# A change to a kernel

A Trainium2 kernel in raw Bass. Each change is traced through the code before it is run; then its result is given, and at the end why.

## The inputs

From the reference program:

~~~python
D_MODEL = 1024
BATCH = 1
SEQ = 512
DEPTH = 2
CHUNK = 64
HEAD_DIM = 64
NORM_EPS = 1e-6
D_FF = 2816
A_HEADS = 4
A_LEFT_CHUNKS = 8
A_REL_PAST = 128
A_REL_SIZE = CHUNK + A_REL_PAST
B_HEADS = 4
B_CONV = 4
C_Q_HEADS = 8
C_KV_HEADS = 2
C_WINDOW = 128
C_WINDOW_CHUNKS = C_WINDOW // CHUNK
ROPE_THETA = 10000.0
N_BRANCH = 3
N_ADA = 9
A_W = A_HEADS * HEAD_DIM
B_W = B_HEADS * HEAD_DIM
C_QW = C_Q_HEADS * HEAD_DIM
C_KVW = C_KV_HEADS * HEAD_DIM
IN_SIZES = (A_W, A_W, A_W, 3 * B_W, B_W, B_HEADS, B_HEADS, C_QW, C_KVW, C_KVW, N_BRANCH * D_MODEL)
IN_TOTAL = 3 * A_W + 4 * B_W + 2 * B_HEADS + C_QW + 2 * C_KVW + N_BRANCH * D_MODEL
F32 = jnp.float32
kernel_name = 'hybrid_chunk_causal_encoder_block'
_drawn_inputs = setup_inputs
def setup_inputs(seed: int = 0) -> dict:
    key = jax.random.key(seed)
    ks = jax.random.split(key, 24)
    def nrm(k, shape, scale):
        return jax.random.normal(k, shape, jnp.float32) * scale
    def gain(k, shape):
        return 1.0 + 0.05 * jax.random.normal(k, shape, jnp.float32)
    dt = jnp.exp(jax.random.uniform(ks[12], (DEPTH, B_HEADS), jnp.float32, math.log(1e-3), math.log(1e-1)))
    return {
        'x': nrm(ks[0], (BATCH, SEQ, D_MODEL), 1.0),
        'c': nrm(ks[1], (BATCH, D_MODEL), 1.0),
        'ada_w': nrm(ks[2], (DEPTH, D_MODEL, N_ADA * D_MODEL), 0.5 * D_MODEL ** -0.5),
        'ada_b': nrm(ks[3], (DEPTH, N_ADA * D_MODEL), 0.1),
        'ffn1_norm_g': gain(ks[4], (DEPTH, D_MODEL)),
        'ffn1_w_in': nrm(ks[5], (DEPTH, D_MODEL, 2 * D_FF), D_MODEL ** -0.5),
        'ffn1_w_out': nrm(ks[6], (DEPTH, D_FF, D_MODEL), D_FF ** -0.5),
        'mix_norm_g': gain(ks[7], (DEPTH, D_MODEL)),
        'mix_w_in': nrm(ks[8], (DEPTH, D_MODEL, IN_TOTAL), D_MODEL ** -0.5),
        'a_rel_bias': nrm(ks[9], (DEPTH, A_HEADS, A_REL_SIZE), 0.5),
        'b_conv_w': nrm(ks[10], (DEPTH, B_CONV, 3 * B_W), B_CONV ** -0.5),
        'b_a_log': jnp.log(jax.random.uniform(ks[11], (DEPTH, B_HEADS), jnp.float32, 1.0, 16.0)),
        'b_dt_bias': dt + jnp.log(-jnp.expm1(-dt)),
        'b_norm_g': gain(ks[13], (DEPTH, HEAD_DIM)),
        'c_sinks': nrm(ks[14], (DEPTH, C_Q_HEADS), 1.0),
        'w_up_a': nrm(ks[15], (DEPTH, A_W, D_MODEL), A_W ** -0.5),
        'w_up_b': nrm(ks[16], (DEPTH, B_W, D_MODEL), B_W ** -0.5),
        'w_up_c': nrm(ks[17], (DEPTH, C_QW, D_MODEL), C_QW ** -0.5),
        'mix_w_out': nrm(ks[18], (DEPTH, D_MODEL, D_MODEL), D_MODEL ** -0.5),
        'ffn2_norm_g': gain(ks[19], (DEPTH, D_MODEL)),
        'ffn2_w_in': nrm(ks[20], (DEPTH, D_MODEL, 2 * D_FF), D_MODEL ** -0.5),
        'ffn2_w_out': nrm(ks[21], (DEPTH, D_FF, D_MODEL), D_FF ** -0.5),
        'final_norm_g': gain(ks[22], (D_MODEL,)),
    }
def setup_inputs(seed=0):
    import zlib
    import numpy as np
    out = dict(_drawn_inputs(seed))
    spreads = {}
    factors = {'ffn1_norm_g': 5.019,
     'mix_norm_g': 3.318,
     'a_rel_bias': 3.478,
     'b_norm_g': 6.765,
     'c_sinks': 46.651,
     'ffn2_norm_g': 5.062}
    for name, (base, spread) in spreads.items():
        noise = np.random.default_rng([zlib.crc32(name.encode()), seed]).standard_normal(out[name].shape)
        drawn = base * np.exp(spread * noise) if base else spread * noise
        out[name] = jnp.asarray(drawn.astype(out[name].dtype))
    for name, factor in factors.items():
        out[name] = (out[name] * factor).astype(out[name].dtype)
    return out
~~~

## The kernel

This version passes the check below. Parts that the changes do not touch are left out, as marked.

~~~python
from contextlib import ExitStack
import numpy as np
import concourse.bass as bass
from concourse import mybir
F32 = mybir.dt.float32
F32R = mybir.dt.float32r
ALU = mybir.AluOpType
ACT = mybir.ActivationFunctionType
AX = mybir.AxisListType
P = 128
D_MODEL, SEQ, DEPTH = 1024, 512, 2
CHUNK, HEAD = 64, 64
# ... lines 13 to 16 left out
NCH = SEQ // CHUNK
# ... lines 18 to 33 left out
QUARTERS_IN_TURN = ((0, 0), (1, 1), (0, 1), (1, 0))
ACROSS = ((slice(0, 64), slice(64, 128)), (slice(64, 128), slice(0, 64)))
PAIRS = TT // 2
# ... lines 37 to 44 stand in the diff
    return g % 2 if g < 17 else (0 if g in (18, 23) else 7)
class Signal:
    def __init__(self, sem, per_layer, credit=0):
        self.sem, self.per_layer, self.credit = sem, per_layer, credit
    def at(self, layer, n):
        return layer * self.per_layer + (n + self.credit)
def encoder_kernel(nc, a, out):
    ctx = ExitStack()
    with ctx:
        base = [16512]
        def place(name, shape, dt, at=None):
            size = 4 * int(np.prod(shape[1:]))
            size = (size + 31) // 32 * 32
            off = base[0] if at is None else at
            if at is None:
                base[0] += size
            return nc.alloc_sbuf_tensor_at(name, shape, dt, offset=off)
        A0 = base[0]
# ... lines 63 to 87 left out
        pick = place("pick", [P, 2 * HALF], F32)
# ... lines 89 to 93 left out
        ident_c = place("ident_c", [P, CHUNK], F32)
        ident_q = place("ident_q", [P, HALF], F32)
        level_mask = place("level_mask", [P, LEVELS, CHUNK], F32)
# ... lines 97 to 117 left out
        sq_h = place("sq_h", [P, 2, SEQ], F32R, A0 + 49152)
        sq_l = place("sq_l", [P, 2, SEQ], F32R, A0 + 53248)
        h32 = place("h32", [P, 2, SEQ], F32, A0 + 57344)
        silu_s = place("silu_s", [P, 2, SEQ], F32, A0 + 61440)
        hh = place("hh", [P, KMAX, SEQ], F32R, A0)
        hl = place("hl", [P, KMAX, SEQ], F32R, A0 + KMAX * 2048)
        t_buf = place("t_buf", [P, 4, SEQ], F32, A0 + 49152)
        ada0 = place("ada0", [P, ADA_LOTS, KD, 4, CHUNK], F32, A0)
        oh = place("oh", [P, KD, SEQ], F32R, A0)
        ol = place("ol", [P, KD, SEQ], F32R, A0 + 16384)
        W0 = A0 + 32768
# ... lines 129 to 132 left out
        wT = place("wT", [P, 2, SEQ], F32, A0)
        k_dec = place("k_dec", [P, TT, 4, HEAD], F32, A0 + 8192)
        st = place("st", [P, NCH + 1, 2, HEAD], F32, A0 + 12288)
        v_beta = place("v_beta", [P, 2, 4, HEAD], F32, A0 + 17408)
        Tm = place("Tm", [P, 8, CHUNK], F32, A0 + 26624)
        Um = place("Um", [P, 8, CHUNK], F32, A0 + 28672)
        Ym = [None] + [place(f"Ym{v}", [P, 8, CHUNK], F32, at)
                       for v, at in enumerate((A0 + 30720, A0 + 4096, A0 + 6144, W0 + 28672, W0 + 30720), 1)]
        cT = place("cT", [P, 8, CHUNK], F32, A0 + 20480)
        eg = place("eg", [P, 2, SEQ], F32, A0 + 12288)
        bb = place("bb", [P, 2 * 8 * CHUNK], F32, A0)
        pc = place("pc", [P, 6, SEQ], F32, W0)
        tails = [RAW0 + j * KMAX * 512 + 4096 for j in range(4)] + [WH0 + j * KMAX * 512 + 4096 for j in range(4)]
# ... lines 146 to 151 stand in the diff
        v_win = sq[:, 0, :].rearrange("p (t n) -> p t n", t=TT)
        v_off = sq[:, 1, 0:(TT - 1) * P].rearrange("p (t n) -> p t n", t=TT - 1)
# ... lines 154 to 157 left out
        PS = ctx.enter_context(nc.psum_tensor("PS", [P, 8, SEQ], F32))
# ... lines 159 to 162 left out
        def sig(name, per_layer=0, credit=0):
            return Signal(ctx.enter_context(nc.semaphore(name)), per_layer, credit)
# ... lines 165 to 236 left out
        db_done = sig("db_done", 2)
# ... lines 238 to 242 left out
        mask_step = sig("mask_step", 2)
        lt_done = sig("lt_done", 2)
# ... lines 245 to 251 stand in the diff
        z_mm = sig("z_mm", 10)
        uw_mm = sig("uw_mm", 2)
# ... lines 254 to 290 left out
        mg_used = sig("mg_used", 8, 2)
        mh_done = sig("mh_done", 8)
        ml_done = sig("ml_done", 8)
# ... lines 294 to 303 stand in the diff
            return (hh, hl) if s == 2 else (uh, ul)
        def out_index(l, sub, half, d):
            return (0, 16, 24)[sub] + (8 * half if sub != 1 else 0) + d
        @block.sync
        def _(e):
# ... lines 309 to 325 left out
            for l in range(DEPTH):
                def ffn(first, name):
                    m0 = first // RAW
                    for half, F in enumerate(F_HALF):
                        start = l == 0 and first == 0 and half == 0
                        if start:
                            for j in range(4):
                                if j < 2:
                                    ada_lot(j)
                                elif j == 2:
                                    for lot in range(2, ADA_LOTS):
                                        if lot == 4:
                                            e.dma_start(cond[:, :], a["c"].broadcast_to([P, KD * P]))\
# ... lines 339 to 341 left out
                        elif half == 0:
                            for j in range(4):
                                load(l, m0, j, a[name + "_in"][l * 44 + j], KD)
                        norms = 0 if half or start else norm_index(l, first // SUB) + 1
# ... lines 346 to 378 left out
        def _(e):
            e.wait_ge(arrived[3].sem, 16)
            for t, src in ((tri, "tri"), (same_chunk, "same_chunk"), (tri_c, "tri_c"), (later_c, "later_c"), (ident_c, "ident_c"),
# ... lines 382 to 397 left out
            def spread_rows(l):
                e.wait_ge(rows_done.sem, rows_done.at(l, 2))
                for c in range(2):
                    for dst, r in ((g_rows, slice(0, 4)), (b_rows, slice(32, 36))):
# ... lines 402 to 406 left out
                for c in range(2):
                    half = slice(64 * c, 64 * c + 64)
                    for dst, src, there in ((gb[half, :], g_rows[c:c + 1].rearrange("c t s j -> c (t s j)"), gb_in),
                                            (bb[half, :], b_rows[c:c + 1].rearrange("c t s j -> c (t s j)"), bb_in)):
                        e.dma_start(dst, src.broadcast_to([64, 16 * CHUNK])).then_inc(there.sem, 16)
# ... lines 412 to 428 left out
        def _(e):
            def unit(l, n, j, K, bank, xh, xl, waits=None, ks=None, used=False):
# ... lines 431 to 484 left out
            def first_units(l, n, banks, s):
# ... lines 486 to 500 left out
                for k in range(KD):
                    for h in range(4):
                        c0 = k * P + HALF * h
# ... lines 504 to 561 left out
            def mixing(l):
# ... lines 563 to 569 left out
                def gates(quarters):
                    for _ in range(quarters):
# ... lines 572 to 574 left out
                        if part == 0:
                            if g == 18:
                                e.wait_ge(exp_done.sem, exp_done.at(l, TT - 1))
                            elif g == 23:
# ... lines 579 to 591 left out
                for m in range(3, 9):
# ... lines 593 to 601 left out
                    if m == 7:
                        e.wait_ge(tables_in.sem, 16 * 10)
                        e.wait_ge(ab_copied.sem, ab_copied.at(l, 1))
                        for t in range(TT):
                            for g in range(4):
                                c0 = t * P + 32 * g
                                mm = e.matmul(PS[32 * g:32 * g + 32, 6, 8 * t:8 * t + 8], ab_T[:, c0:c0 + 32],
# ... lines 609 to 611 left out
                for i in range(4):
                    proj(9 + i)
                    if i == 1:
                        e.wait_ge(ab_v.sem, ab_v.at(l, 4))
                        e.wait_ge(ab_a.sem, ab_a.at(l, 5))
                        for t in range(TT):
                            for r, c, table in ((slice(0, 4), 0, tri), (slice(32, 36), 16, ident)):
# ... lines 619 to 635 left out
                halves = (slice(0, 64), slice(64, 128))
                def key_products(q):
                    if q:
                        e.wait_ge(qe_done.sem, qe_done.at(l, q))
                    for x2 in range(2):
                        for tp in range(2):
                            for pair in range(2):
                                for par, c in QUARTERS_IN_TURN:
                                    r = halves[par]
                                    c0 = (2 * q + tp) * P + c * CHUNK
                                    o0 = (4 * x2 + 2 * tp + pair) * CHUNK
                                    mm = e.matmul(PS[halves[c], 2 + par, o0:o0 + CHUNK], bp[r, 2 + pair, c0:c0 + CHUNK],
                                                  bp[r, (2 if x2 == 0 else 0) + pair, c0:c0 + CHUNK],
# ... lines 649 to 656 left out
                def squares(bank, lhs, rhs):
                    for ts in range(8):
                        for h in range(2):
                            r, o = halves[h], halves[h if rhs is None else 1 - h]
# ... lines 661 to 683 stand in the diff
                    if n >= 1:
                        e.wait_ge(st_done.sem, st_done.at(l, n))
                    settle()
                    for s in HALVES_IN_TURN:
                        par, pair = s // 2, s % 2
                        r = slice(64 * par, 64 * par + 64)
# ... lines 690 to 692 left out
                def values_to_state(n):
                    t, pb = n // 2, 64 * (n % 2)
                    bank, c0 = (2 + n % 2, 2 * P) if n < NCH // 2 else (4 + n % 2, 0)
                    e.wait_ge(vnew_done.sem, vnew_done.at(l, n + 1))
                    settle()
                    for s in HALVES_IN_TURN:
                        par, pair = s // 2, s % 2
                        mm = e.matmul(PS[64 * par:64 * par + 64, bank, c0 + pair * HEAD:c0 + (pair + 1) * HEAD],
# ... lines 701 to 713 left out
                for q in range(PAIRS):
                    if q:
                        gates(2)
                    for lv in range(LEVELS):
                        g = LEVELS * q + lv
                        e.wait_ge(ct_done.sem, ct_done.at(l, g + 1))
                        if lv == 0:
                            if q:
                                e.wait_ge(uw_done.sem, uw_done.at(l, q))
                            else:
                                e.wait_ge(rows_done.sem, rows_done.at(l, 2))
                            squares(7, cT, None).then_inc(y_mm.sem, 1)
                        else:
                            e.wait_ge(tm_done.sem, tm_done.at(l, 5 * q + lv))
                            left_products(lv).then_inc(y_mm.sem, 1)
                            if q and lv <= NCH // 2:
                                if lv == 1:
                                    e.wait_ge(st_zero.sem, st_zero.at(l, 1))
                                state_to_values(lv - 1)
# ... lines 733 to 735 left out
                        if lv == 0 and q:
                            by_token(2 * q)
# ... lines 738 to 751 stand in the diff
                    squares(5, Um, vb)
                    for tp in range(2):
                        for pair in range(2):
                            for c, par in QUARTERS_IN_TURN:
                                r, ts = halves[1 - c], 4 * tp + 2 * par + pair
                                mm = e.matmul(PS[halves[par], 6 + c, (2 * tp + pair) * CHUNK:(2 * tp + pair + 1) * CHUNK],
                                              kb[r, ts, :], Um[r, ts, :], start=True, stop=True)
# ... lines 759 to 770 left out
                for t in range(TT):
                    for pair in range(2):
                        o0 = (TT * pair + t) * CHUNK
                        for c, par in QUARTERS_IN_TURN:
                            ts = 2 * par + pair
                            mm = e.matmul(PS[halves[par], 6 + c, o0:o0 + CHUNK], u_val[halves[c], t, ts, :],
                                          intra[halves[c], t, ts, :], start=False, stop=True, skip_group_check=True)
# ... lines 778 to 823 left out
                for t in range(TT):
                    if t == TT - 1:
                        gates(6)
                    else:
# ... lines 828 to 831 left out
                        elif t == 1:
# ... lines 833 to 936 left out
        def steps(e, l, first, count, K, nxt, split, use, to_norm=False, deferred=None):
# ... lines 938 to 965 left out
        def _(e):
            def split(l, m0, i, j, K):
                e.wait_ge(arrived[j].sem, l * (16 * UNITS // RAW) + 16 * i + 16 * (m0 + 1))
                e.wait_ge(unit_done.sem, l * UNITS + 4 * i + (4 * m0 + j + 1))
                e.activation(wh[:, j % 2, 0:K * P], raw[:, j, 0:K * P], ACT.Copy).then_inc(hi_ready.sem, 1)
# ... lines 971 to 984 left out
            def norm(l, s, n):
# ... lines 986 to 989 left out
                e.activation(h32[:, 1, :], PS[:, 6, :], ACT.Copy).then_inc(rstd_kept.sem, 1)
# ... lines 991 to 1000 left out
            def ffn(l, s, first, last):
                base_f = 22 * (s // 2)
                for half, F in enumerate(F_HALF):
                    f0 = base_f + F_HALF[0] * half
                    def use_in(i, j):
# ... lines 1006 to 1015 left out
                        else:
                            e.wait_ge(h_done.sem, f + 3)
                            dst = hh[:, bass.ds(2 * i + j // 2, 1), :].rearrange("p a n -> p (a n)")
                            e.activation(dst, h32[:, j // 2, :], ACT.Copy).then_inc(hh_done.sem, 1)
# ... lines 1020 to 1033 left out
                    steps(e, l, first, 8, F, None if half == 1 and last_norm else KD, split, use_out,
                          half == 1 and not last_norm)
                    first += 8
            def mixing(l):
# ... lines 1038 to 1040 left out
                def project(m, dst, bank):
# ... lines 1042 to 1048 left out
                    e.activation(dst, PS[:, bank, :], ACT.Silu if m in (6, 7) else ACT.Copy).then_inc(in_done.sem, 1)
                def projected_a(i):
                    multiplied(l, MIX + M_A + i)
                    e.activation(pc[:, i, :], PS[:, 7, :], ACT.Copy).then_inc(in_done.sem, 1)
# ... lines 1053 to 1055 left out
                def gate_step(g):
# ... lines 1057 to 1063 left out
                    e.activation(hold[:, :], PS[:, gate_bank(g), :], ACT.Copy).then_inc(in_done.sem, 1)
# ... lines 1065 to 1079 left out
                def decays(q):
                    e.wait_ge(diff_done.sem, diff_done.at(l, q + 1))
                    if q:
                        e.wait_ge(lt_done.sem, lt_done.at(l, q))
                        e.wait_ge(qe_done.sem, qe_done.at(l, q))
                    e.activation(dcy[:, :, :], lT[q][:, :, :], ACT.Exp).then_inc(decay_done.sem, 1)
                for m in range(14):
                    project(m, bp[:, m, :] if m < M_C else ct[m - M_C][:, :], m % 4)
                    if m == 6:
                        e.wait_ge(ab_mm.sem, ab_mm.at(l, 1))
                        e.activation(ab_T[:, :], PS[:, 6, :], ACT.Copy).then_inc(ab_copied.sem, 1)
# ... lines 1091 to 1109 left out
                    if m == 10:
                        e.wait_ge(rows_mm.sem, rows_mm.at(l, 1))
                        for r in (slice(0, 4), slice(32, 36)):
                            e.activation(ab_T[r, :], PS[r, 7, :], ACT.Copy).then_inc(rows_done.sem, 1)
# ... lines 1114 to 1118 left out
                e.activation(eg[:, :, :], eg[:, :, :], ACT.Exp).then_inc(eg_done.sem, 1)
                for q in range(PAIRS):
                    for lv in range(LEVELS):
# ... lines 1122 to 1128 stand in the diff
                        if lv == 3 and q + 1 < PAIRS:
                            decays(q + 1)
                    e.wait_ge(uw_mm.sem, uw_mm.at(l, q + 1))
                    e.activation(u_val[:, 2 * q:2 * q + 2, :, :].rearrange("p t s n -> p (t s n)"), PS[:, 5, :], ACT.Copy)
                    for c in range(2):
                        by_chunk = wT[:, :, 2 * P * q:2 * P * (q + 1)].rearrange("p a (t c n) -> p c t a n", t=2, c=2)
                        last = e.activation(by_chunk[:, c, :, :, :], PS[:, 6 + c, 0:4 * CHUNK]
                                            .rearrange("p (t a n) -> p t a n", t=2, a=2), ACT.Copy)
                    last.then_inc(uw_done.sem, 1)
# ... lines 1138 to 1140 left out
                for c in range(2):
                    by_chunk = bp[:, 4:6, :].rearrange("p a n -> p (a n)").rearrange("p (u c n) -> p c u n", c=2, n=CHUNK)
                    last = e.activation(by_chunk[:, c, :, :], PS[:, 6 + c, :].rearrange("p (u n) -> p u n", n=CHUNK), ACT.Copy)
                last.then_inc(o_done.sem, 1)
# ... lines 1145 to 1156 left out
                e.activation(v_win, PS[:, 6, :].rearrange("p (t n) -> p t n", t=TT), ACT.Copy)
                e.activation(v_off, PS[:, 3, 0:(TT - 1) * P].rearrange("p (t n) -> p t n", t=TT - 1), ACT.Copy)\
                    .then_inc(vt_done.sem, 1)
                def normalised_hi(i):
                    e.wait_ge(on_step.sem, on_step.at(l, 3 * (i + 1)))
                    e.activation(oh[:, 2 + i, :], bp[:, 4 + i, :], ACT.Copy).then_inc(ob_hi.sem, 1)
                def probs_T(n, banks, dst):
                    e.wait_ge(pt_mm.sem, pt_mm.at(l, n + 1))
                    e.activation(dst, banks, ACT.Copy).then_inc(pt_done.sem, 1)
                for t in range(TT):
                    cols = slice((t % 2) * P, (t % 2 + 1) * P)
# ... lines 1168 to 1181 left out
                    elif t == 2:
# ... lines 1183 to 1186 left out
                    elif t == TT - 1:
# ... lines 1188 to 1196 left out
                    e.activation(oh[:, 4:8, t * P:(t + 1) * P], PS[:, 6, :].rearrange("p (a n) -> p a n", a=4),
                                 ACT.Copy).then_inc(o_hi.sem, 1)
# ... lines 1199 to 1205 left out
                e.activation(v_tok[:, :, :].rearrange("p t (y n) -> p y t n", y=2),
                             PS[:, 4:6, :].rearrange("p y (t n) -> p y t n", t=TT), ACT.Copy).then_inc(vt_done.sem, 1)
                n = TT
                for t in range(TT):
                    w = (t + 1) * P
                    e.wait_ge(negmax_done.sem, negmax_done.at(l, 4 + t + 1))
                    for h in range(4):
                        sh = sco[:, 2 * h:2 * h + 2, :].rearrange("p a n -> p (a n)")
                        last = e.activation(sh[:, 0:w], sh[:, 0:w], ACT.Exp, bias=mx[:, 16 + h:17 + h],
                                            accum_out=mx[:, 32 + h:33 + h])
                    last.then_inc(exp_done.sem, 1)
# ... lines 1217 to 1225 left out
                    e.activation(oh[:, 0:2, t * P:(t + 1) * P], PS[:, 6, 0:256].rearrange("p (a n) -> p a n", a=2),
                                 ACT.Copy).then_inc(o_hi.sem, 1)
                def sigmoids(d):
                    e.wait_ge(gate_back[d % 2].sem, gate_back[d % 2].at(l, 48 * (d // 2 + 1)))
                    for b in range(3):
                        last = e.activation(g_in[d % 2][b][:, :], g_in[d % 2][b][:, :], ACT.Sigmoid)
                    last.then_inc(sig_done.sem, 1)
# ... lines 1233 to 1235 left out
                for d in range(KD):
# ... lines 1237 to 1243 left out
                    e.activation(uh[:, d, :], up_m[:, 3 + d % 2, :], ACT.Copy).then_inc(mh_done.sem, 1)
# ... lines 1245 to 1290 left out
        def _(e):
# ... lines 1292 to 1306 left out
            def scaled_lo(l, s, d):
                e.wait_ge(yh_done.sem, 8 * norm_index(l, s) + d + 1)
                yh, yl = scaled_rows(s)
                STT(out=yl[:, d, :], in0=x[:, d, :], scalar=scale_eff[:, d:d + 1], in1=yh[:, d, :],
                    op0=ALU.mult, op1=ALU.subtract).then_inc(yl_done.sem, 1)
# ... lines 1312 to 1323 left out
            def norm(l, s, n):
# ... lines 1325 to 1337 left out
                for k in range(KD):
                    e.wait_ge(uh_done.sem, uh_done.at(l, 8 * s + k + 1))
                    STT(out=ul[:, k, :], in0=t_buf[:, k % 4, :], scalar=mod[:, k:k + 1], in1=uh[:, k, :],
                        op0=ALU.add, op1=ALU.subtract).then_inc(ul_done.sem, 1)
# ... lines 1342 to 1369 left out
            def residual(l, s, half, d, bank):
                STT(out=x[:, d, :], in0=PS[:, bank, :], scalar=gate_eff[:, d:d + 1], in1=x[:, d, :],
                    op0=ALU.mult, op1=ALU.add).then_inc(x_done.sem, 1)
            def ffn(l, s, first, last):
                base_f = 22 * (s // 2)
                for half, F in enumerate(F_HALF):
                    f0 = base_f + F_HALF[0] * half
                    def use_in(i, j):
# ... lines 1378 to 1380 left out
                        multiplied(l, first + j, i)
# ... lines 1382 to 1392 left out
                        TTo(hl[:, slot, :].rearrange("p a n -> p (a n)"), h32[:, j // 2, :],
                            hh[:, slot, :].rearrange("p a n -> p (a n)"), ALU.subtract).then_inc(hl_done.sem, 1)
# ... lines 1395 to 1397 left out
                        elif half == 0:
                            ada_next(l, i + ADA_MAIN // 2, j // 2)
                    apart = half == 0 and (l, s) != (0, 0)
                    n = first
                    steps(e, l, first, 2 * F, KD, F, split, use_in, False,
                          (lambda: times_root(l, n, (0, 2), (silu_s[:, 0, :], h32[:, 0, :]))) if apart else None)
                    first += 2 * F
# ... lines 1405 to 1410 left out
                    def use_out(i, j):
                        multiplied(l, first + j, i)
# ... lines 1413 to 1419 left out
                        elif s == 2 and half == 0 and j % 2:
                            ada_next(l, i + (ADA_MAIN // 2 + 6), j // 2)
                    steps(e, l, first, 8, F, None if half == 1 and not to_norm else KD, split, use_out, to_norm)
                    first += 8
            def mixing(l):
                def ahead(n):
                    split(l, (n + 2) // 4, 0, (n + 2) % 4, KD)
                def ab_decay():
# ... lines 1428 to 1431 left out
                    STT(out=by_t(0), in0=by_t(192), scalar=-1.0,
                        in1=sc[:, 224:228].unsqueeze(1).broadcast_to([P, TT, 4]), op0=ALU.mult, op1=ALU.mult)\
# ... lines 1434 to 1439 left out
                by_s = lambda m: m.unsqueeze(1).broadcast_to([P, 8, CHUNK])
                pair_of = lambda m, q: m[:, 512 * q:512 * q + 512].rearrange("p (s n) -> p s n", s=8)
                def differences(q):
                    e.wait_ge(gb_in.sem, gb_in.at(l, 32))
                    TTo(lT[q][:, :, :], pair_of(gb, q), sc[:, 128 + 8 * q:136 + 8 * q].unsqueeze(2)
                        .broadcast_to([P, 8, CHUNK]), ALU.subtract).then_inc(diff_step.sem, 1)
                    e.wait_ge(diff_step.sem, diff_step.at(l, q + 1))
                    TTo(lT[q][:, :, :], lT[q][:, :, :], by_s(later_c[:, :]), ALU.add).then_inc(diff_done.sem, 1)
# ... lines 1448 to 1454 stand in the diff
                        ab_decay()
                    if m == 11:
# ... lines 1457 to 1459 left out
                        TTo(sc[:, 208:224], sc[:, 144:160], sc[:, 128:144], ALU.subtract).then_inc(ab_v.sem, 1)
# ... lines 1461 to 1472 left out
                    elif m >= 8:
                        ahead(MIX + m)
                    if 8 <= m <= 11:
# ... lines 1476 to 1480 left out
                        TTo(sq_l[:, i % 2, :], sq[:, i % 2, :], sq_h[:, i % 2, :], ALU.subtract).then_inc(l2_lo.sem, 1)
# ... lines 1482 to 1492 left out
                    if m == 6:
                        TTo(a_bias[:, :, :], a_bias[:, :, :], a_mask[:, :].unsqueeze(1).broadcast_to([P, 4, 2 * P]),
                            ALU.add).then_inc(bias_masked.sem, 1)
                    if m == 7:
                        for lv in range(1, LEVELS):
                            e.memset(Ym[lv][:, :, :], 0.0)
                    if m == 7:
# ... lines 1500 to 1502 left out
                        TTo(by_t(64), sc[:, 32:64].rearrange("p (t s) -> p t s", t=TT)[:, :, 0:4],
                            small[:, 0:4].unsqueeze(1).broadcast_to([P, TT, 4]), ALU.add).then_inc(ab_v.sem, 1)
# ... lines 1505 to 1508 left out
                slots = lambda v: v.rearrange("p (b a) n -> p b a n", a=2)
                ps8 = lambda b: PS[:, b, :].rearrange("p (s n) -> p s n", s=8)
                tiles = lambda v: v[:, :, :].rearrange("p (t s) n -> p t s n", t=2)
                def per_head(c, r=slice(0, P)):
                    return sc[r, c:c + 4].rearrange("p (b a) -> p b a", a=2).unsqueeze(3)\
                        .broadcast_to([r.stop - r.start, 2, 2, HEAD])
                def products(q, x2, dst, factor):
                    for par in range(2):
                        last = TTo(dst[:, :, 2 * par:2 * par + 2, :],
                                   PS[:, 2 + par, 256 * x2:256 * x2 + 256].rearrange("p (t a n) -> p t a n", t=2, a=2),
                                   factor[:, :, 2 * par:2 * par + 2, :], ALU.mult)
                    return last
                def within(q):
                    e.wait_ge(kk_mm.sem, kk_mm.at(l, q + 1))
                    products(q, 1, intra[:, 2 * q:2 * q + 2, :, :], tiles(dcy)).then_inc(mask_step.sem, 1)
# ... lines 1524 to 1530 stand in the diff
                        e.wait_ge(eg_done.sem, eg_done.at(l, 1))
                        e.tensor_copy(egl[:, :, :], eg[:, :, CHUNK - 1::CHUNK])
                    v = bp[:, 0:2, 2 * P * q:2 * P * (q + 1)]
                    TTo(v, v, eg[:, :, 2 * P * q:2 * P * (q + 1)], ALU.mult).then_inc(qe_done.sem, 1)
                def tokens(t):
# ... lines 1536 to 1538 left out
                    for r, o in ACROSS:
                        TTo(slots(v_beta[o, tp, :, :]), heads(PS[r, 4, 256:512]), per_head(16 + 4 * t, r), ALU.mult)
                        TTo(slots(k_beta[o, tp, :, :]), heads(PS[r, 4, 0:256]), per_head(192 + 4 * t, r), ALU.mult)
                    TTo(slots(k_dec[:, t, :, :]), heads(PS[:, 4, 0:256]), per_head(160 + 4 * t), ALU.mult)\
# ... lines 1543 to 1549 left out
                def new_values(n):
                    t, pb = n // 2, 64 * (n % 2)
                    e.wait_ge(ws_mm.sem, ws_mm.at(l, n + 1))
                    for par in range(2):
                        v = u_val[pb:pb + 64, t, 2 * par:2 * par + 2, :]
                        last = TTo(v, v, PS[pb:pb + 64, 2 + par, 0:2 * HEAD].rearrange("p (a n) -> p a n", a=2),
                                   ALU.subtract)
                    last.then_inc(vnew_done.sem, 1)
                def new_state(n):
                    bank, c0 = (2 + n % 2, 2 * P) if n < NCH // 2 else (4 + n % 2, 0)
# ... lines 1560 to 1562 left out
                    for pair in range(2):
                        last = STT(out=st[:, n + 1, pair, :], in0=st[:, n, pair, :], scalar=egl[:, pair, n:n + 1],
                                   in1=PS[:, bank, c0 + pair * HEAD:c0 + (pair + 1) * HEAD], op0=ALU.mult, op1=ALU.add)
                    last.then_inc(st_done.sem, 1)
                betas(0)
                lower(0)
                for q in range(PAIRS):
# ... lines 1570 to 1572 left out
                    e.wait_ge(lt_done.sem, lt_done.at(l, q + 1))
                    def blocks(lv):
                        g = LEVELS * q + lv
# ... lines 1576 to 1591 stand in the diff
                    for lv in range(LEVELS):
                        g = LEVELS * q + lv
                        early = q and lv == 0
                        if early:
                            ahead(MIX + gate_unit(GATE_AT[g]))
# ... lines 1597 to 1602 stand in the diff
                            blocks(lv + 1)
                        if GATE_AT[g] is not None and not early:
                            ahead(MIX + gate_unit(GATE_AT[g]))
                        if lv == LEVELS - 1 and q + 1 < PAIRS:
                            lower(q + 1)
# ... lines 1608 to 1618 stand in the diff
                            new_state(lv - 1)
                        if lv < 2:
                            tokens(2 * q + lv)
# ... lines 1622 to 1638 left out
                for i in range(2):
                    e.wait_ge(on_hi.sem, on_hi.at(l, i + 1))
                    e.wait_ge(on_sq.sem, on_sq.at(l, i + 1))
                    TTo(sq_l[:, i, :], sq[:, i, :], sq_h[:, i, :], ALU.subtract).then_inc(on_lo.sem, 1)
# ... lines 1643 to 1654 left out
                def normalised_lo(i):
                    e.wait_ge(ob_hi.sem, ob_hi.at(l, i + 1))
                    TTo(ol[:, 2 + i, :], bp[:, 4 + i, :], oh[:, 2 + i, :], ALU.subtract).then_inc(ob_lo.sem, 1)
                def score_maxima_c(t):
                    e.wait_ge(s_mm.sem, s_mm.at(l, t + 1))
                    scores = PS[:, 2 * (t % 2):2 * (t % 2) + 2, :].rearrange("p b (c n) -> p (b c) n", c=4)
                    if t == 0:
                        STT(out=sco[:, :, 0:P], in0=scores, scalar=HEAD ** -0.5,
                            in1=c_mask[:, :].unsqueeze(1).broadcast_to([P, 8, P]),
# ... lines 1664 to 1672 left out
                    TTo(mx[:, 24:32], small[:, 16:24], mx[:, 8:16], ALU.subtract).then_inc(s_step.sem, 1)
                def probs_c(t):
                    cols = slice((t % 2) * P, (t % 2 + 1) * P)
# ... lines 1676 to 1680 left out
                    TTo(sco[:, :, cols], sco[:, :, cols], mx[:, 56:64].unsqueeze(2).broadcast_to([P, 8, P]), ALU.mult)\
                        .then_inc(prob_done.sem, 1)
                def output_lo_c(t):
                    e.wait_ge(o_hi.sem, o_hi.at(l, t + 1))
                    TTo(ol[:, 4:8, t * P:(t + 1) * P], PS[:, 6, :].rearrange("p (a n) -> p a n", a=4),
                        oh[:, 4:8, t * P:(t + 1) * P], ALU.subtract).then_inc(o_lo.sem, 1)
# ... lines 1687 to 1726 left out
                def output_lo_a(t):
                    e.wait_ge(o_hi.sem, o_hi.at(l, 4 + t + 1))
                    TTo(ol[:, 0:2, t * P:(t + 1) * P], PS[:, 6, 0:256].rearrange("p (a n) -> p a n", a=2),
                        oh[:, 0:2, t * P:(t + 1) * P], ALU.subtract).then_inc(o_lo.sem, 1)
# ... lines 1731 to 1739 left out
                def merged_lo(d):
                    e.wait_ge(mh_done.sem, mh_done.at(l, d + 1))
                    TTo(ul[:, d, :], up_m[:, 3 + d % 2, :], uh[:, d, :], ALU.subtract).then_inc(ml_done.sem, 1)
                for d in range(KD):
# ... lines 1744 to 1747 left out
                    for b in (2, 1):
                        e.wait_ge(up_part.sem, up_part.at(l, 2 * d + 3 - b))
                        last = TTo(up_m[:, b, :], g_in[d % 2][b][:, :], PS[:, 3 * (d % 2) + b, :], ALU.mult)
                    last.then_inc(mg_part.sem, 1)
# ... lines 1752 to 1798 left out
            def first_lo(k):
                e.wait_ge(uh_done.sem, k + 1)
                e.wait_ge(t_done.sem, k + 1)
                TTo(ul[:, k, :], first_t[k % 4], uh[:, k, :], ALU.subtract).then_inc(ul_done.sem, 1)
# ... lines 1803 to 1838 left out
def _layout(i):
# ... lines 1840 to 1845 left out
    first = i["ada_w"][0, :, 0:2 * D_MODEL].reshape(KD, P, 2, KD, 4, HALF)
# ... lines 1847 to 1917 left out
~~~

## The check

Each version is built for the chip and then run in the instruction-level simulator with its race detector on. The run must end, and the outputs must be finite and agree with the reference within bounds. A version can fail by a data race, a semaphore race, a deadlock, NaN or inf, wrong values, a read of memory that it has not written, or a refusal by the build. The simulator fills memory that was never written with NaN and refuses most reads of bytes that still belong to an earlier tile.

## Change 1, to the kernel above

~~~diff
--- before.py
+++ after.py
@@ -37,8 +37,12 @@
 GATES_Y = (1, 1, 1, 1, 2, 1, 1, 1, 1, 1, 2, 1)
 GATE_AT = (0, 1, 2, 3, 4, None, 5, 6, 7, 8, 9, 10)
 LEVELS = 6
+ACROSS_SLOTS, OWN_SLOTS = range(0, 6), range(6, 8)
+FIRST_SLOTS, LATE_SLOTS = range(0, 4), range(4, 8)
+U_STEPS = 2 * LEVELS - 2
 PT_AT = (1, 1, 0, 1)
 HALF = CHUNK // 2
+OWN_AT = 2 * HALF
 def gate_unit(g):
     return 14 + g if g < 17 else M_A + 6 + g - 17
 def gate_bank(g):
@@ -146,6 +150,7 @@
         ct = [place(f"ct{j}", [P, SEQ], F32, tails[j]) for j in range(6)]
         g_in = [[place(f"g_in{q}{b}", [P, SEQ], F32, tails[3 * q + b]) for b in range(3)] for q in range(2)]
         xn = [place(f"xn{d}", [P, SEQ], F32, tails[d]) for d in range(KD)]
+        own_half = place("own_half", [P, 2, CHUNK], F32, A0 + 22528)
         lT = [place("lT0", [P, 8, CHUNK], F32, A0 + 24576), place("lT1", [P, 8, CHUNK], F32, tails[6])]
         dcy = place("dcy", [P, 8, CHUNK], F32, tails[7])
         v_tok = place("v_tok", [P, TT, 2 * P], F32, W0 + 12288)
@@ -245,7 +250,7 @@
         tok_done = sig("tok_done", 4)
         qe_done = sig("qe_done", 2)
         ct_done = sig("ct_done", 12)
-        u_done = sig("u_done", 12)
+        u_done = sig("u_done", 2 * U_STEPS)
         tm_done = sig("tm_done", 10)
         y_mm = sig("y_mm", 12)
         y_done = sig("y_done", 10)
@@ -294,10 +299,14 @@
         out_ready = sig("out_ready")
         out_done = [sig(f"out_done{j}") for j in range(2)]
         block = ctx.enter_context(nc.Block())
-        def half_columns(m, lv, which):
-            return m[:, :, :].rearrange("p s (b two w) -> p (s b) two w", two=2, w=2 ** lv)[:, :, which, :]
-        def half_bank(bank, lv):
-            return PS[:, bank, 0:8 * HALF].rearrange("p (b w) -> p b w", w=2 ** lv)
+        def half_columns(m, lv, which, slots=range(8)):
+            return m[:, slots[0]:slots[-1] + 1, :].rearrange("p s (b two w) -> p (s b) two w", two=2, w=2 ** lv)[:, :, which, :]
+        def half_bank(bank, lv, slots=range(8), at=0):
+            return PS[:, bank, at + slots[0] * HALF:at + (slots[-1] + 1) * HALF].rearrange("p (b w) -> p b w", w=2 ** lv)
+        def u_made(q, lv, late=False):
+            return U_STEPS * q + (2 * lv + late if 0 < lv < LEVELS - 1 else U_STEPS if lv else 1)
+        def u_ready(q, lv):
+            return u_made(q, lv - 1, lv > 1)
         def norm_index(l, s):
             return 3 * l + s - 1
         def scaled_rows(s):
@@ -661,23 +670,42 @@
                             mm = e.matmul(PS[o, bank, ts * CHUNK:(ts + 1) * CHUNK], lhs[r, ts, :],
                                           ident_c[r, :] if rhs is None else rhs[r, ts, :], start=True, stop=True)
                     return mm
-                def half_square(bank, lhs, rhs, lv, which, ts, h, across):
+                def half_square(bank, lhs, rhs, lv, which, ts, h, across, at=0):
                     r, o = halves[h], halves[1 - h if across else h]
                     v = rhs[r, ts, :].rearrange("p (b two w) -> p b two w", two=2, w=2 ** lv)[:, :, which, :]
-                    return e.matmul(PS[o, bank, ts * HALF:(ts + 1) * HALF].rearrange("p (b w) -> p b w", w=2 ** lv),
+                    c0 = at + ts * HALF
+                    return e.matmul(PS[o, bank, c0:c0 + HALF].rearrange("p (b w) -> p b w", w=2 ** lv),
                                     lhs[r, ts, :], v, start=True, stop=True)
+                def update_u(lv, ts, h, late=False):
+                    return half_square(7 if late else 6, Ym[lv], Um, lv, 1, ts, h, False, 8 * HALF if late else 0)
+                def left(lv, ts, h):
+                    across = ts in ACROSS_SLOTS
+                    return half_square(5 if across else 7, cT, Tm, lv, 0, ts, h, across, 0 if across else OWN_AT)
+                def update_t(lv, ts, h):
+                    across = ts in ACROSS_SLOTS
+                    return half_square(7 if across else 6, Um, Ym[lv], lv, 0, ts, h, across, 0 if across else OWN_AT)
                 def left_products(lv):
-                    for ts in range(8):
+                    late = LATE_SLOTS if lv > 1 else ()
+                    for n in range(6):
                         for h in range(2):
-                            mm = half_square(5, cT, Tm, lv, 0, ts, h, True)
+                            mm = left(lv, ACROSS_SLOTS[n], h)
+                        for h in range(2):
+                            if n < 2:
+                                mm = left(lv, OWN_SLOTS[n], h)
+                            elif n - 2 < len(late):
+                                mm = update_u(lv - 1, late[n - 2], h, True)
                     return mm
                 def updates(lv):
-                    for ts in range(8):
+                    if lv == LEVELS - 1:
+                        for ts in range(8):
+                            for h in range(2):
+                                mm = update_u(lv, ts, h)
+                        return mm
+                    for n in range(6):
                         for h in range(2):
-                            mm = half_square(6, Ym[lv], Um, lv, 1, ts, h, False)
-                        if lv < LEVELS - 1:
-                            for h in range(2):
-                                mm = half_square(7, Um, Ym[lv], lv, 0, ts, h, True)
+                            mm = update_t(lv, ACROSS_SLOTS[n], h)
+                        for h in range(2):
+                            mm = update_t(lv, OWN_SLOTS[n], h) if n < 2 else update_u(lv, FIRST_SLOTS[n - 2], h)
                     return mm
                 def state_to_values(n):
                     pb = 64 * (n % 2)
@@ -738,14 +766,14 @@
                         gates(GATES_Y[g])
                         if lv > 0:
                             e.wait_ge(y_done.sem, y_done.at(l, 5 * q + lv))
-                            e.wait_ge(u_done.sem, u_done.at(l, g))
+                            e.wait_ge(u_done.sem, u_done.at(l, u_ready(q, lv)))
                             updates(lv).then_inc(z_mm.sem, 1)
                             if q and lv <= NCH // 2:
                                 values_to_state(lv - 1)
                         gates(2)
                         if lv == 0:
                             by_token(2 * q + 1)
-                    e.wait_ge(u_done.sem, u_done.at(l, LEVELS * (q + 1)))
+                    e.wait_ge(u_done.sem, u_done.at(l, u_made(q, LEVELS - 1)))
                     e.wait_ge(tok_done.sem, tok_done.at(l, 2 * (q + 1)))
                     vb = v_beta[:, :, :, :].rearrange("p t s n -> p (t s) n")
                     kb = k_beta[:, :, :, :].rearrange("p t s n -> p (t s) n")
@@ -1122,7 +1150,8 @@
                         g = LEVELS * q + lv
                         if lv >= 1:
                             e.wait_ge(y_mm.sem, y_mm.at(l, g + 1))
-                            e.activation(half_columns(Ym[lv], lv, 0), half_bank(5, lv), ACT.Copy)\
+                            e.activation(half_columns(Ym[lv], lv, 0, ACROSS_SLOTS), half_bank(5, lv, ACROSS_SLOTS), ACT.Copy)
+                            e.activation(half_columns(Ym[lv], lv, 0, OWN_SLOTS), half_bank(7, lv, OWN_SLOTS, OWN_AT), ACT.Copy)\
                                 .then_inc(y_done.sem, 1)
                         if GATE_AT[g] is not None:
                             gate_step(GATE_AT[g])
@@ -1448,7 +1477,9 @@
                 def betas(q):
                     e.wait_ge(decay_done.sem, decay_done.at(l, q + 1))
                     e.wait_ge(bb_in.sem, bb_in.at(l, 32))
-                    TTo(lT[q][:, :, :], dcy[:, :, :], pair_of(bb, q), ALU.mult).then_inc(db_done.sem, 1)
+                    own = slice(OWN_SLOTS[0], OWN_SLOTS[-1] + 1)
+                    TTo(lT[q][:, 0:own.start, :], dcy[:, 0:own.start, :], pair_of(bb, q)[:, 0:own.start, :], ALU.mult)
+                    TTo(own_half[:, :, :], dcy[:, own, :], pair_of(bb, q)[:, own, :], ALU.mult).then_inc(db_done.sem, 1)
                 times_root(l, MIX, (0, 1), (bp[:, 0, :], bp[:, 1, :]))
                 for m in range(14):
                     if m == 9:
@@ -1524,7 +1555,14 @@
                 def lower(q):
                     e.wait_ge(kk_mm.sem, kk_mm.at(l, q + 1))
                     e.wait_ge(db_done.sem, db_done.at(l, q + 1))
-                    products(q, 0, tiles(lT[q]), tiles(lT[q])).then_inc(lt_done.sem, 1)
+                    by_pair = lambda v: v.rearrange("p (a n) -> p a n", a=2)
+                    low = tiles(lT[q])[:, :, 0:2, :]
+                    TTo(low, PS[:, 2, 0:256].rearrange("p (t a n) -> p t a n", t=2, a=2), low, ALU.mult)
+                    TTo(lT[q][:, 2:4, :], by_pair(PS[:, 3, 0:128]), lT[q][:, 2:4, :], ALU.mult)
+                    own = slice(OWN_SLOTS[0], OWN_SLOTS[-1] + 1)
+                    for r, o in ACROSS:
+                        last = TTo(lT[q][o, own, :], by_pair(PS[r, 3, 128:256]), own_half[r, :, :], ALU.mult)
+                    last.then_inc(lt_done.sem, 1)
                 def decayed_q(q):
                     e.wait_ge(kk_mm.sem, kk_mm.at(l, q + 1))
                     if q == 0:
@@ -1576,16 +1614,22 @@
                         if g >= 1:
                             e.wait_ge(y_mm.sem, y_mm.at(l, g))
                         if lv == 1:
-                            e.wait_ge(u_done.sem, u_done.at(l, LEVELS * q + 1))
+                            e.wait_ge(u_done.sem, u_done.at(l, u_made(q, 0)))
                         TTo(cT[:, :, :], lT[q][:, :, :], by_s(level_mask[:, lv, :]), ALU.mult).then_inc(ct_done.sem, 1)
                     blocks(0)
                     e.wait_ge(ct_done.sem, ct_done.at(l, LEVELS * q + 1))
                     if q:
                         e.wait_ge(uw_mm.sem, uw_mm.at(l, q))
+                    n_across, n_own = len(ACROSS_SLOTS), len(OWN_SLOTS)
                     for r, o in ACROSS:
-                        last = TTo(Um[o, :, :], ident_c[r, :].unsqueeze(1).broadcast_to([64, 8, CHUNK]), cT[r, :, :],
-                                   ALU.subtract)
-                    last.then_inc(u_done.sem, 1)
+                        TTo(Um[o, 0:n_across, :], ident_c[r, :].unsqueeze(1).broadcast_to([64, n_across, CHUNK]),
+                            cT[r, 0:n_across, :], ALU.subtract)
+                    TTo(Um[:, n_across:, :], ident_c[:, :].unsqueeze(1).broadcast_to([P, n_own, CHUNK]), cT[:, n_across:, :],
+                        ALU.subtract).then_inc(u_done.sem, 1)
+                    def subtract_u(lv, slots, late=False):
+                        second = half_columns(Um, lv, 1, slots)
+                        bank = half_bank(7, lv, slots, 8 * HALF) if late else half_bank(6, lv, slots)
+                        TTo(second, second, bank, ALU.subtract).then_inc(u_done.sem, 1)
                     if q == 0:
                         within(0)
                         decayed_q(0)
@@ -1597,6 +1641,10 @@
                         if lv == 0:
                             e.wait_ge(y_mm.sem, y_mm.at(l, g + 1))
                             TTo(Tm[:, :, :], by_s(ident_c[:, :]), ps8(7), ALU.subtract).then_inc(tm_done.sem, 1)
+                        if lv > 1:
+                            e.wait_ge(y_mm.sem, y_mm.at(l, g + 1))
+                            e.wait_ge(u_done.sem, u_done.at(l, u_made(q, lv - 1)))
+                            subtract_u(lv - 1, LATE_SLOTS, True)
                         if q and 1 <= lv <= NCH // 2:
                             new_values(lv - 1)
                         if lv < LEVELS - 1:
@@ -1608,11 +1656,12 @@
                         if lv >= 1:
                             e.wait_ge(z_mm.sem, z_mm.at(l, 5 * q + lv))
                             if lv < LEVELS - 1:
-                                first = half_columns(Tm, lv, 0)
-                                TTo(first, first, half_bank(7, lv), ALU.subtract).then_inc(tm_done.sem, 1)
-                            e.wait_ge(u_done.sem, u_done.at(l, g))
-                            second = half_columns(Um, lv, 1)
-                            TTo(second, second, half_bank(6, lv), ALU.subtract).then_inc(u_done.sem, 1)
+                                first = half_columns(Tm, lv, 0, OWN_SLOTS)
+                                TTo(first, first, half_bank(6, lv, OWN_SLOTS, OWN_AT), ALU.subtract)
+                                first = half_columns(Tm, lv, 0, ACROSS_SLOTS)
+                                TTo(first, first, half_bank(7, lv, ACROSS_SLOTS), ALU.subtract).then_inc(tm_done.sem, 1)
+                            e.wait_ge(u_done.sem, u_done.at(l, u_ready(q, lv)))
+                            subtract_u(lv, FIRST_SLOTS if lv < LEVELS - 1 else range(8))
                         if q and 1 <= lv <= NCH // 2:
                             if lv == 1:
                                 e.wait_ge(st_zero.sem, st_zero.at(l, 1))
~~~

### Trace

1. Hunks in order.
- Constants: `ACROSS_SLOTS` 0..5, `OWN_SLOTS` 6..7, `FIRST_SLOTS` 0..3, `LATE_SLOTS` 4..7, `U_STEPS` = 10, `OWN_AT` = 64.
- New SBUF tensor `own_half` at A0+22528.
- `u_done` goes from 12 to 20 per layer.
- `half_columns` takes slots, `half_bank` takes slots and an offset; `u_made` and `u_ready` are new.
- TensorE: `left_products` writes banks 5 and 7, `updates` banks 6 and 7.
- TensorE: two `u_done` waits are renumbered.
- ScalarE: the `Ym` copy becomes two copies, from banks 5 and 7.
- VectorE: `betas` splits into `lT` slots 0..5 and `own_half`.
- VectorE: `lower` becomes four products.
- VectorE: `blocks` wait renumbered, `Um` start split, `subtract_u` new.
- VectorE: a late `subtract_u` for `lv > 1`.
- VectorE: the `Tm` update splits; `subtract_u` replaces the `Um` update.

2. Space. `own_half` is 2·64·4 = 512 bytes, 22528..23040. `cT` ends at 20480+2048 = 22528, `v_beta` at 19456, and `lT0` starts at 24576. The placement of `k_beta` is left out. `betas(q)` writes `own_half` before `lower(q)` reads it, behind `db_done` on that write. The site of `betas(1)` is left out. No printed tensor of this phase overlaps.

3. Counts of `u_done`, q = 0. The increments in order: the `Um` start gives 1, first lv1 gives 2, late lv1 (issued at lv2) 3, first lv2 4, late 5, first lv3 6, late 7, first lv4 8, late lv4 (at lv5) 9, all of lv5 10. `u_made(0,0)` = 1, `u_made(0,1)` = 2, `u_made(0,4,True)` = 9, `u_made(0,5)` = 10. `u_ready`: lv1 → 1, lv2 → 3, lv5 → 9. For q = 1 everything adds 10, total 20. Can a wait close a cycle? TensorE's `updates(2)` needs 3, which VectorE gives after `y_mm >= g+1`, raised by `left_products(2)` earlier in TensorE's program. Each wait points backward.

4. PSUM columns, fp32, `HALF` = 32. `left` across: bank 5, 0..192. `left` own: bank 7, 64+6·32 = 256..320. Late `update_u`: bank 7, 256+4·32 = 384..512, the bank's end. `update_t` across: bank 7, 0..192; own: bank 6, 256..320. First `update_u`: bank 6, 0..128, and 0..256 at lv5. The `half_bank` readers use the same offsets. Every matmul has `start=True, stop=True`, so each overwrites its columns and only clears bits elsewhere.

5. Values. For slots 6..7 `lower` writes `lT[q][o]` from `PS[r, 3, 128:256]` (tp 1, par 1, so ts 6, 7) times `own_half[r]`, so these slots are stored with halves swapped. Then `cT` is swapped, `squares(7, cT, None)` writes half h from half h, so `Tm` is swapped, and `Um` takes `cT` without crossing: chunk c lands on half 1−c, as for the across slots. `left` and `update_t` without crossing keep `Ym` at 1−c and `Tm` swapped. The late `Um` update of lv−1 reads `Um` slots 4..7, unchanged since `u_ready(q, lv-1)`, which `updates(lv-1)` already waited for. The arithmetic agrees if `level_mask` is equal on both halves; its table is left out.

6. Row tiles on TensorE. The Trainium skill, PSUM — Partial Sum Buffer, states that different row tiles must not write one bank at once and that collisions go by bank × quadrant. In `left_products`, h = 0 and h = 1 across write bank 5 on partitions 64..127 and 0..63; the own pair writes bank 7 on 0..63 and 64..127. Neighbours differ in bank or quadrant. In bank 7 every `left_products` matmul has r = o; bank 5 always has o = 1−r. `updates` keeps the same rule: bank 7 crossed, bank 6 uncrossed. The mapping of bank 7 flips only between calls, behind `y_done` and `tm_done` chains from `y_mm` and `z_mm`.

7. Readers of bank 7 after `left_products(lv)`, lv ≥ 2. Take q = 0, lv = 2, g = 2. ScalarE: `e.wait_ge(y_mm.sem, y_mm.at(l, g + 1))`, a copy out of bank 5, then `half_bank(7, lv, OWN_SLOTS, OWN_AT)`, bank 7 columns 256..320, all 128 partitions. VectorE: `e.wait_ge(y_mm.sem, y_mm.at(l, g + 1))`, `e.wait_ge(u_done.sem, u_done.at(l, u_made(q, lv - 1)))`, then `subtract_u(lv - 1, LATE_SLOTS, True)`, which reads `half_bank(7, lv, slots, 8 * HALF)`, bank 7 columns 384..512, all 128 partitions. Is there a wait between them? Both are released by `y_mm >= 3`. `u_done >= 2` is VectorE's own earlier increment. VectorE does not wait on `y_done` before `subtract_u`, and ScalarE does not wait on `u_done` before its second copy. The printed lines before the VectorE block are `early`, `ahead` and `if lv == 0`, none on `y_done`. The Trainium skill, PSUM — Partial Sum Buffer, states that any two engines on one bank × quadrant collide, a ScalarE read with a VectorE read included, also at disjoint columns. ScalarE's bank 5 copy delays its bank 7 read somewhat, but that is timing and not an order. The pair recurs at lv 2..5, for both q and both layers. This is an unordered bank conflict.

8. TensorE against those readers. `updates(lv)` writes bank 7 after `y_done >= 5q+lv` and `u_done >= u_ready`, which covers both bank 7 reads. The `y_done` increment sits on the second ScalarE copy; the first, on bank 5, precedes it in the queue. `left_products(lv+1)` writes bank 7 after `tm_done`, carried by the bank 7 read of `Tm`. The bank 6 read of the own slots comes before it on VectorE; `updates(lv+1)` overwrites bank 6 only after `u_ready`, a later VectorE increment. `gate_bank` gives banks 0 and 1 for g up to 10, away from these.

9. Neighbours and operands on VectorE. The four products in `lower` write disjoint slots or halves of `lT[q]`. The three `Um` starts write disjoint slots; the two `Tm` updates also. The late `subtract_u` touches slots 4..7 while the previous one touched 0..3, with a wait between. The crossed product has one PSUM input and one SBUF input, both on half r, and outputs on o; one PSUM input is allowed. Shapes: `lT[q][:, 0:6, :]` against 6 slots of `dcy` and `bb`; at lv5 `half_bank(7, 4, LATE_SLOTS, 256)` is 8 blocks of 16, matching 4 slots × 2 blocks. Nothing illegal appears.

10. Weighing. Counts, offsets, layouts and the TensorE waits close. The one open finding is step 7: ScalarE and VectorE read bank 7 on the same quadrants, released by the same `y_mm` value with nothing between them, first at layer 0, q = 0, lv = 2. The missing order holds on every schedule. The forecast is a PSUM bank conflict reported as a data race; a pass would need the check to let two readers share a bank.

Verdict before the run: it fails with a data race (chance of passing: 20 in 100).

### Result

The version failed with a data race.

~~~text
PsumBankConflict: PSUM bank conflict (core 0): DVE READ(PS) and the earlier Activation READ(PS) both use PSUM bank 7, partitions 0-31, and nothing orders them: the earlier instruction is Activation instruction #229 and engine DVE is only synchronized with Activation instructions through #225.
Prior Instruction I-11355 : ACT Activation out=[dt.float32@Ym2_121_set+384:[[512, 128], [8, 16], [1, 4]]] in=[dt.float32@PS_set+3840:[[4096, 128], [1, 64]], 0, 1, 0] func=ActivationFunctionType.Copy  update:S[y_done]++1
Current Instruction I-14334 : DVE TensorTensor wait:S[u_done]>=2 out=[dt.float32@Um_119_set+258:[[512, 128], [4, 64], [1, 2]]] in=[dt.float32@Um_119_set+258:[[512, 128], [4, 64], [1, 2]], dt.float32@PS_set+3968:[[4096, 128], [1, 128]]] op=AluOpType.subtract  update:S[u_done]++1
~~~

## Trying a fix

Step 7 found this: Activation #229 is ScalarE's copy of bank 7 from element 3840 (column 256), and the DVE read at 3968 is column 384. DVE is synchronized only through #225. The late subtraction must wait for that copy's `y_done`, count `5 * q + lv`.

~~~diff
--- before.py
+++ after.py
@@ -1645,4 +1645,5 @@
                             e.wait_ge(y_mm.sem, y_mm.at(l, g + 1))
                             e.wait_ge(u_done.sem, u_done.at(l, u_made(q, lv - 1)))
+                            e.wait_ge(y_done.sem, y_done.at(l, 5 * q + lv))
                             subtract_u(lv - 1, LATE_SLOTS, True)
                         if q and 1 <= lv <= NCH // 2:
~~~

The wait orders every late read of bank 7 after ScalarE's last copy from it, at `lv` 2 to 5 in both `q`. VectorE already depended on that count through `z_mm` later in the same level, and the printed lines between contain nothing that the copy appears to need, so a deadlock is unlikely. The remaining risk is a hidden fault, mainly an overlap of `own_half` with a tensor whose placement is left out. Chance of passing: 84 in 100.

The patched version passed the check.

The passing run confirms that one wait on `y_done` before the late subtraction orders the two reads of bank 7, and that no deadlock or second fault shows; it was not run on a chip. The patch cures the fault. It gives up the overlap of that subtraction, and of the VectorE work behind it, with ScalarE's two `Ym` copies. One hunk covers `lv` 2 to 5, and no other place to mend is printed.

## Why change 1 failed

The rule is in the Trainium skill, PSUM — Partial Sum Buffer: two engines must not use one bank × quadrant at once, two reads at disjoint columns included. Before the change, ScalarE's `Ym` copy read bank 5 only.

By that skill page, reads that overlap in time on a chip raise a collision error and mostly return wrong data; this was not run on a chip.

The trace in hindsight. The forecast was right. Step 7 decided it and holds. One sentence of step 9 is false, without effect on the verdict: the three `Um` starts do not all write disjoint slots, since the two crossed ones both write slots 0..5 and are disjoint only by partition half. The result settles the doubt in step 10: the check refuses two unordered readers of one bank. Step 2 (`k_beta` placement, site of `betas(1)`), step 5 (`level_mask` equal on both halves) and the gate numbers in step 8 rested on left-out lines. The patched version keeps those lines and passed, so nothing there failed the check in the simulator. The trace named no second fault, and the run of the patched version showed none.

To carry over. When a change packs two matmul results into one PSUM bank, list every engine that reads or writes that bank after the shared completion semaphore, and find the wait that orders each pair of accesses by two engines on the same bank × quadrant, here ScalarE's read against VectorE's. Disjoint columns do not separate them; different quadrants or different banks do. When a wait is added for that, check that what it waits for does not depend on lines that come after it.
